# A change to a kernel

A Trainium2 kernel in raw Bass. Each change is traced through the code before it is run; then its result is given, and at the end why.

## The inputs

From the reference program:

~~~python
D_MODEL = 1024
BATCH = 1
SEQ = 256
DEPTH = 2
MIX_WIDTH = 1024
MIX_A = MIX_WIDTH // 2
MIX_B = MIX_WIDTH - MIX_A
MIX_C = MIX_WIDTH // 2
MIX_D = MIX_WIDTH - MIX_C
MLSTM_HEADS = 4
MLSTM_DH = MIX_A // MLSTM_HEADS
MLSTM_CHUNK = 64
LRU_HEADS = 4
LRU_DH = MIX_B // LRU_HEADS
LRU_CONV = 4
LRU_C = 8.0
S5_GROUP = 16
S5_GROUPS = MIX_C // S5_GROUP
S5_STATE = 64
GLA_HEADS = 4
GLA_DK = 64
GLA_DV = MIX_D // GLA_HEADS
GLA_GATE_RANK = 16
GLA_GATE_TEMP = 16.0
GLA_CHUNK = 64
N_EXPERTS = 64
TOP_K = 8
N_GROUPS = 8
TOPK_GROUPS = 4
D_EXPERT = 256
D_SHARED = 256
ROUTED_SCALE = 2.5
MOE_BLOCK = 128
N_EVEN = (DEPTH + 1) // 2
N_ODD = DEPTH // 2
ALPHA = (2.0 * DEPTH) ** 0.25
BETA = (8.0 * DEPTH) ** -0.25
EPS = 1e-5
F32 = jnp.float32
EVEN_SPLITS = [MIX_A, 2 * MIX_A, 3 * MIX_A, 4 * MIX_A, 4 * MIX_A + 2 * MLSTM_HEADS, 4 * MIX_A + 2 * MLSTM_HEADS + MIX_B]
EVEN_IN = 4 * MIX_A + 2 * MLSTM_HEADS + 2 * MIX_B
kernel_name = 'hybrid_mlstm_rglru_s5_gla_moe_deepnorm'
~~~

The reference program's inputs, by name, type and shape:

~~~text
x: float32 [1, 256, 1024]
ln1_w: float32 [2, 1024]
ln1_b: float32 [2, 1024]
ln2_w: float32 [2, 1024]
ln2_b: float32 [2, 1024]
w_out: float32 [2, 1024, 1024]
w_in_even: float32 [1, 1024, 3080]
mlstm_gate_b: float32 [1, 8]
mlstm_norm_w: float32 [1, 512]
lru_conv_w: float32 [1, 4, 512]
lru_conv_b: float32 [1, 512]
lru_wa: float32 [1, 4, 128, 128]
lru_ba: float32 [1, 512]
lru_wx: float32 [1, 4, 128, 128]
lru_bx: float32 [1, 512]
lru_lambda: float32 [1, 512]
w_in_odd: float32 [1, 1024, 2064]
s5_lam_re: float32 [1, 32, 64]
s5_lam_im: float32 [1, 32, 64]
s5_b_re: float32 [1, 32, 64, 16]
s5_b_im: float32 [1, 32, 64, 16]
s5_c_re: float32 [1, 32, 16, 64]
s5_c_im: float32 [1, 32, 16, 64]
s5_d: float32 [1, 512]
s5_log_dt: float32 [1, 32]
s5_glu_w: float32 [1, 512, 512]
s5_glu_b: float32 [1, 512]
gla_gate_w: float32 [1, 16, 256]
gla_gate_b: float32 [1, 256]
gla_norm_w: float32 [1, 512]
router_w: float32 [2, 1024, 64]
router_bias: float32 [2, 64]
exp_w_gate: float32 [2, 64, 1024, 256]
exp_w_up: float32 [2, 64, 1024, 256]
exp_w_down: float32 [2, 64, 256, 1024]
sh_w_gate: float32 [2, 1024, 256]
sh_w_up: float32 [2, 1024, 256]
sh_w_down: float32 [2, 256, 1024]
~~~

## The kernel

This version passes the check below. Parts that the changes do not touch are left out, as marked.

~~~python
import numpy as np
from contextlib import ExitStack
import concourse.bass as bass
from concourse import mybir
F32 = mybir.dt.float32
BF16 = mybir.dt.bfloat16
I32 = mybir.dt.int32
ALU = mybir.AluOpType
ACT = mybir.ActivationFunctionType
AX = mybir.AxisListType
P = 128
D = 1024
SEQ = 256
TT = SEQ // P
KC = D // P
NH = 4
DK = 64
LC = 64
NT = 16
NE = 64
NG = 8
TOPK = 8
TOPK_GROUPS = 4
DE = 256
JE = DE // P
CAP = 64
MAX_PASS = SEQ // CAP
NSLOT = 4
PAIRS = NE // 2
ALPHA = 4.0 ** 0.25
EPS = 1e-5
ROUTED_SCALE = 2.5
EW = KC * DE
BIG = 1e30
class Chain:
    def __init__(self, eng, sem):
        self.eng, self.sem, self.n = eng, sem, 0
    def link(self, ins):
        self.n += 1
        ins.then_inc(self.sem, 1)
        self.eng.wait_ge(self.sem, self.n)
class Banks:
    def __init__(self, tiles, full, done_a, done_d, jobs, fixed, turns=8):
        self.tiles, self.full_sem, self.done = tiles, full, {"a": done_a, "d": done_d}
        self.jobs, last, count, turn = {}, {}, {"a": 0, "d": 0}, 0
        for i, (name, reader) in enumerate(jobs):
            b = fixed[name] if name in fixed else turn % turns
            turn += name not in fixed
            if reader:
                count[reader] += 1
            self.jobs[name] = (b, i + 1, reader, count.get(reader, 0), last.get(b))
            last[b] = name
    def tile(self, name):
        return self.tiles[self.jobs[name][0]]
    def full(self, name):
        return self.full_sem, self.jobs[name][1]
    def read(self, name):
        _, _, reader, n, _ = self.jobs[name]
        return self.done[reader], n
    def wait_free(self, pe, name):
        before = self.jobs[name][4]
        if before:
            pe.wait_ge(*self.read(before))
def build(nc, A, out, stages=("mix0", "moe0", "mix1", "moe1")):
    ctx = ExitStack()
    with ctx:
        def sb(name, shape, dt=F32):
            return ctx.enter_context(nc.sbuf_tensor(name, shape, dt))
        def sem(name):
            return ctx.enter_context(nc.semaphore(name))
        def sems(prefix, names):
            return {n: sem(f"{prefix}{n}") for n in names.split()}
# ... lines 73 to 88 left out
        bank = [ctx.enter_context(nc.psum_tensor(f"bank{i}", [P, 512], F32)) for i in range(8)]
        onehot_f = sb("onehot", [P, 512])
        onehot = onehot_f[:, 0:2 * TT * CAP].bitcast(BF16).rearrange("p (u t a s) -> p u t a s", u=2, t=TT, a=2)
        gated = sb("gated_onehot", [P, 2, TT, 2, CAP])
        onehotT_f = sb("onehotT", [P, 2, TT, P])
        onehotT = onehotT_f[:, :, :, :].rearrange("p u t s -> p (u t s)")[:, 0:TT * P].bitcast(BF16)\
            .rearrange("p (u t s) -> p u t s", u=2, t=TT)
        slot_gate = sb("slot_gate", [P, 2])
        xg = sb("gathered_xT", [P, KC, 2 * CAP])
        sg = sb("silu_gate", [P, DE])
        hslot = sb("hidden", [P, DE])
        hm = sb("hiddenT", [P, JE, P])
        ysb = sb("expert_out", [P, D])
        h_rest = (ysb[:, :], xg[:, :, :].rearrange("p c s -> p (c s)"))
        rw = sb("router_w", [P, KC, NE])
        rbias = sb("router_bias", [P, NE])
        scores = sb("scores", [P, TT, NE])
# ... lines 106 to 113 left out
        gcmp2 = sb("gcmp2", [P, TT, NG, NG])
        grank = sb("grank", [P, TT, NG])
        best = sb("best", [P, TT, 8])
        argw = sb("decay_scores", [P, NH, SEQ + P])
        y_part = argw[:, :, :].rearrange("p h n -> p (h n)").bitcast(BF16).rearrange("p (i n) -> p i n", i=3)
        wsum = sb("wsum", [P, TT])
        rank = sb("rank", [P, TT, NE + 2])
        cw = sb("combine_w", [P, TT, NE + 2])
# ... lines 122 to 141 left out
        S = sems("s_", "x_loaded consts dve_chain act_chain pool_chain h_ready ring_used out_stored "
                 "ln_stats ln_std")
        LN = [sems(f"ln{k}_", "params") for k in range(4)]
        MO = [sems(f"moe{l}_", "router_in tA tD hT_a hT_d rank_next sh_gu sh_silu sh_hidden scores_psum scores "
                   "chosen rank_psum npass gather_lo gather_hi onehot gated pt_full pt_ready "
                   "xg_lo xg_hi gu_full silu hidden ht_full ht_ready y_lo_full y_hi_full y_lo y_hi "
                   "acc_full top_parts rest low_part y_rest y_parts") for l in range(2)]
        M0 = sems("m0_", "params full done_a done_d splus rows em xc lam_exp log_a a_t gain root "
                  "expd hstat hstd yhead y_lru out_full")
        M1 = sems("m1_", "cols params full done_a done_d zeros dt ang sine coef bbar step_re step_im cneg "
# ... lines 152 to 158 left out
        def ring_add(name, parts):
            ring.append((name, parts))
# ... lines 161 to 185 left out
        def slot_of(name):
            return wring[:, ring_no[name] % 2, :]
# ... lines 188 to 191 left out
        def ring_load(sp, n):
            if n >= 2:
                sp.wait_ge(S["ring_used"], n - 1)
            for off, c, w, src in ring[n][1]:
                sp.dma_start(wring[:, n % 2, off:off + c * w].rearrange("p (c w) -> p c w", w=w), src)\
                  .then_inc(ring_in[n % 2], 16)
        def ring_arrived(eng, name):
            n = ring_no[name]
            parts = sum(len(ring[m][1]) for m in range(n + 1) if m % 2 == n % 2)
            eng.wait_ge(ring_in[n % 2], 16 * parts)
        def ew_gu(s, c):
            return ew[:, s, 0:2 * EW].rearrange("p (w c f) -> p w c f", w=2, c=KC)[:, :, c, :]
        def ew_d(s):
            return ew[:, s, 2 * EW:3 * EW].rearrange("p (j n) -> p j n", j=JE)
        stage_no = {st: k for k, st in enumerate(stages)}
        block = ctx.enter_context(nc.Block())
        def wait_h(eng, st, t=TT - 1):
            k = stage_no[st]
            if k == 0:
                eng.wait_ge(S["x_loaded"], 16)
            else:
                eng.wait_ge(S["h_ready"], TT * (k - 1) + t + 1)
        def expert_load(sp, m, l, e, s):
            src_g = A["exp_w_gate"][l, e].rearrange("(p c) f -> p (c f)", c=KC)
            src_u = A["exp_w_up"][l, e].rearrange("(p c) f -> p (c f)", c=KC)
            sp.dma_start(ew[:, s, 0:EW], src_g).then_inc(m["gu_in"][s], 16)
            sp.dma_start(ew[:, s, EW:2 * EW], src_u).then_inc(m["gu_in"][s], 16)
        def down_src(l, e):
            return A["exp_w_down"][l, e].rearrange("(p j) n -> p (j n)", j=JE)
        def sp_ln_params(sp, k, w, b):
            if k:
                sp.wait_ge(S["h_ready"], TT * k)
            sp.dma_start(lnw[:, :], w.partition_broadcast(P)).then_inc(LN[k]["params"], 16)
            sp.dma_start(lnb[:, :], b.partition_broadcast(P)).then_inc(LN[k]["params"], 16)
        def sp_mix0(sp):
            k = stage_no["mix0"]
            for dst, src in ((wgate[:, :, 0:8], A["w_in_even"][0].rearrange("(p c) n -> p c n", c=KC)[:, :, 2048:2056]),
# ... lines 229 to 233 left out
                             (onehot_f[:, :],
                              A["mlstm_norm_w"][0].partition_broadcast(P))):
                sp.dma_start(dst, src).then_inc(M0["params"], 16)
            for name in ("xb0", "k0", "q0", "v0", "gb0", "o0", "out_b0", "out_a0"):
                ring_load(sp, ring_no[name])
            sp_ln_params(sp, k, A["ln1_w"][0], A["ln1_b"][0])
        def sp_mix1(sp):
            k = stage_no["mix1"]
            ring_load(sp, ring_no["u1"])
            if k:
                sp.wait_ge(MO[0]["acc_full"], TT)
            for dst, src in ((xg[:, :, :].rearrange("p c s -> p (c s)"), A["b_odd"]),
                             (wgate[:, :, :], A["w_in_odd"][0].rearrange("(p c) n -> p c n", c=KC)[:, :, 2048:2064]),
                             (gate_w[:, :], A["gla_gate_w"][0]),
                             (onehot_f[:, :],
                              A["gla_norm_w"][0].partition_broadcast(P))):
                sp.dma_start(dst, src).then_inc(M1["params"], 16)
            if k:
                sp.wait_ge(S["h_ready"], TT * k)
# ... lines 253 to 257 left out
        def first_load(sp, m, l, s):
            expert_load(sp, m, l, s, s)
            sp.dma_start(ew[:, s, 2 * EW:3 * EW], down_src(l, s)).then_inc(m["d_in"][s], 16)
        EARLY_SLOTS = (2, 1)
# ... lines 262 to 279 left out
            def group(base, it):
                for u in range(2):
                    sp.wait_ge(m["gu_full"], (base - 1) * 2 + u + 1)
                    for s in (2 * u, 2 * u + 1):
                        expert_load(sp, m, l, it * NSLOT + s, s)
                    sp.wait_ge(m["y_hi_full"], (base - 1) * 2 + u + 1)
                    for s in (2 * u, 2 * u + 1):
                        sp.dma_start(ew[:, s, 2 * EW:3 * EW], down_src(l, it * NSLOT + s)).then_inc(m["d_in"][s], 16)
# ... lines 288 to 295 left out
        def view(off, *shape, base=ws):
            n = int(np.prod(shape))
            v = base[:, off:off + n]
            if len(shape) == 2:
                v = v.rearrange("p (a b) -> p a b", a=shape[0])
            if len(shape) == 3:
                v = v.rearrange("p (a b c) -> p a b c", a=shape[0], b=shape[1])
            return v
        DH = 128
# ... lines 305 to 310 left out
        V = dict(views)
# ... lines 312 to 334 left out
        W = dict(views)
# ... lines 336 to 357 left out
        N_STEPS = 8
# ... lines 359 to 405 left out
        def pool_bbar(pool, chain):
            pool.wait_ge(M1["params"], 64)
            pool.wait_ge(M1["coef"], 1)
            cr = prm[:, 8, :].unsqueeze(2).broadcast_to([P, NT, 32])
            ci = prm[:, 9, :].unsqueeze(2).broadcast_to([P, NT, 32])
            nc.gpsimd.tensor_tensor(W["bbar"][:, 0], W["braw"][:, 0], cr, ALU.mult)
            nc.gpsimd.tensor_tensor(W["bbar"][:, 1], W["braw"][:, 1], cr, ALU.mult)
            nc.gpsimd.tensor_tensor(W["bbar"][:, 2], W["braw"][:, 1], ci, ALU.mult)
            chain.link(nc.gpsimd.tensor_tensor(W["bbar"][:, 3], W["braw"][:, 0], ci, ALU.mult))
            nc.gpsimd.tensor_tensor(W["bbar"][:, 0], W["bbar"][:, 0], W["bbar"][:, 2], ALU.subtract)
            nc.gpsimd.tensor_tensor(W["bbar"][:, 1], W["bbar"][:, 1], W["bbar"][:, 3], ALU.add).then_inc(M1["bbar"], 1)
        def pool_moe(pool, l):
            m = MO[l]
            for t in range(TT):
                pool.wait_ge(m["top_parts"], t + 1)
                nc.gpsimd.tensor_tensor(h_rest[t], h[:, t, :], h_part[l][0][:, t, :], ALU.subtract).then_inc(m["rest"], 1)
# ... lines 422 to 465 left out
        N_CONSTS = 8
        def channel_major(pe, B, w, name, i):
            B.wait_free(pe, f"{name}{i}")
            for a in range(2):
                for c in range(KC):
                    last = nc.tensor.matmul(B.tile(f"{name}{i}")[:, a * SEQ:(a + 1) * SEQ],
                                            w[:, c, (2 * i + a) * P:(2 * i + a + 1) * P], hT[:, c, :],
                                            start=(c == 0), stop=(c == KC - 1))
            last.then_inc(B.full_sem, 1)
            return last
        def token_major(pe, B, w, name, t):
            B.wait_free(pe, f"{name}{t}")
            for c in range(KC):
                last = nc.tensor.matmul(B.tile(f"{name}{t}")[:, :], hT[:, c, t * P:(t + 1) * P], w[:, c, :],
                                        start=(c == 0), stop=(c == KC - 1))
            last.then_inc(B.full_sem, 1)
        def ring_view(name, chunks=KC):
            return slot_of(name).rearrange("p (c n) -> p c n", c=chunks)
        def ring_done(pe, B, name):
            pe.wait_ge(*B.full(name))
            pe.sem_inc(S["ring_used"], 1)
        def pe_transposes(pe, B, st):
            for t in range(TT):
                wait_h(pe, st, t)
                for b in range(4):
                    for c in (2 * b, 2 * b + 1):
                        last = nc.tensor.transpose(B.tile(f"T{b}")[:, (c % 2) * SEQ + t * P:(c % 2) * SEQ + (t + 1) * P],
                                                   h[:, t, :].rearrange("p (q c) -> p c q", c=KC)[:, c, :],
                                                   ident[:, :])
                    if t == TT - 1:
                        last.then_inc(B.full_sem, 1)
            for b in range(4):
                pe.wait_ge(*B.read(f"T{b}"))
        def pe_out(pe, B, l, mixT, part, out_full=None):
# ... lines 500 to 514 left out
        def pe_mix0(pe):
            B = B0
# ... lines 517 to 519 left out
            for g in range(2):
                for c in range(KC):
                    last = nc.tensor.matmul(B.tile("gates")[0:NH, g * SEQ:(g + 1) * SEQ], wgate[:, c, g * NH:(g + 1) * NH],
# ... lines 523 to 532 left out
            for i, row in enumerate((0, 5)):
                for t in range(TT):
                    last = nc.tensor.transpose(B.tile("cols")[:, (i * TT + t) * NH:(i * TT + t + 1) * NH],
                                               rows[:, row, t * P:(t + 1) * P], ident[0:NH, 0:NH])
            last.then_inc(B.full_sem, 1)
            for i in range(2):
                B.wait_free(pe, f"bc{i}")
                for a in range(2):
                    last = nc.tensor.matmul(B.tile(f"bc{i}")[:, a * SEQ:(a + 1) * SEQ], sel[:, 2 * i + a, :],
# ... lines 542 to 544 left out
            for name, w in (("r", wa_v), ("i", wx_v)):
                for i in range(2):
                    B.wait_free(pe, f"{name}{i}")
                    for a in range(2):
                        last = nc.tensor.matmul(B.tile(f"{name}{i}")[:, a * SEQ:(a + 1) * SEQ], w[:, 2 * i + a, :],
# ... lines 550 to 556 left out
            for hd in range(NH):
                B.wait_free(pe, f"S{hd}")
                nc.tensor.matmul(B.tile(f"S{hd}")[:, 0:SEQ], V["kT"][:, hd, 0:P], V["qT"][:, hd, :], start=True, stop=True)
                nc.tensor.matmul(B.tile(f"S{hd}")[:, SEQ:SEQ + P], V["kT"][:, hd, P:SEQ], V["qT"][:, hd, P:SEQ],
# ... lines 561 to 566 left out
            for hd in range(NH):
                B.wait_free(pe, f"N{hd}")
                pe.wait_ge(*B.read(f"S{hd}"))
                acc = B.tile(f"N{hd}")
# ... lines 571 to 586 left out
        def pe_mix1(pe):
            B = B1
# ... lines 589 to 591 left out
            for c in range(KC):
                last = nc.tensor.matmul(B.tile("low")[0:16, 0:SEQ], wgate[:, c, :], hT[:, c, :],
# ... lines 594 to 601 left out
            for a in range(2):
                last = nc.tensor.matmul(B.tile("ga")[:, a * SEQ:(a + 1) * SEQ], gate_w[:, a * P:(a + 1) * P],
# ... lines 604 to 606 left out
            for w in range(2):
                B.wait_free(pe, f"bT{w}")
                for q in range(4):
                    last = nc.tensor.transpose(B.tile(f"bT{w}")[:, q * P:(q + 1) * P],
# ... lines 611 to 614 left out
            def inputs(tiles):
                for i in tiles:
                    q, j = i // 4, 32 * (i % 4)
                    B.wait_free(pe, f"bu{i}")
                    for w in range(2):
                        last = nc.tensor.matmul(B.tile(f"bu{i}")[:, w * SEQ:(w + 1) * SEQ], W["bT"][j:j + 32, w, q, :],
                                                W["uT"][j:j + 32, q, :], start=True, stop=True)
                    last.then_inc(B.full_sem, 1)
            def outputs(tiles):
                for i in tiles:
                    q, j = i // 4, 32 * (i % 4)
                    pe.wait_ge(M1["x"], i + 1)
                    for w in range(2):
                        last = nc.tensor.matmul(bank[6 + q // 2][j:j + 32, (q % 2) * SEQ:(q % 2 + 1) * SEQ],
                                                W["craw"][:, w, i, :], W["x"][:, i % 4, w, :], start=(w == 0), stop=(w == 1))
                    last.then_inc(M1["y5"], 1)
# ... lines 631 to 645 left out
            for hh in range(2):
                B.wait_free(pe, f"att{hh}")
                for pr in range(2):
                    for t in range(TT):
                        last = nc.tensor.matmul(B.tile(f"att{hh}")[:, (2 * pr + t) * P:(2 * pr + t + 1) * P],
# ... lines 651 to 655 left out
            for pr in range(2):
                for t in range(TT):
                    last = nc.tensor.transpose(B.tile("keT")[:, (2 * pr + t) * P:(2 * pr + t + 1) * P],
# ... lines 659 to 664 left out
            for c in range(3):
                t, lo = c // 2, (c % 2) * LC
                B.wait_free(pe, f"U{c}")
                for hd in range(NH):
                    last = nc.tensor.matmul(B.tile(f"U{c}")[:, hd * P:(hd + 1) * P],
# ... lines 670 to 679 left out
            for t in range(TT):
                B.wait_free(pe, f"o{t}")
                for hd in range(NH):
                    dst = B.tile(f"o{t}")[:, hd * P:(hd + 1) * P]
# ... lines 684 to 701 left out
            for i in range(2):
                B.wait_free(pe, f"gl{i}")
                for a in range(2):
                    for q in range(4):
                        last = nc.tensor.matmul(B.tile(f"gl{i}")[:, a * SEQ:(a + 1) * SEQ],
# ... lines 707 to 716 left out
        def pe_head_transposes(pe, B):
            for i in range(2):
                B.wait_free(pe, f"yT{i}")
                for a in range(2):
                    for t in range(TT):
                        last = nc.tensor.transpose(B.tile(f"yT{i}")[:, a * SEQ + t * P:a * SEQ + (t + 1) * P],
                                                   hbuf[:, t, (2 * i + a) * P:(2 * i + a + 1) * P], ident[:, :])
                last.then_inc(B.full_sem, 1)
            for i in range(2):
                pe.wait_ge(*B.read(f"yT{i}"))
        def pe_transpose_h(pe, l):
            m = MO[l]
            for t in range(TT):
                wait_h(pe, f"moe{l}", t)
                for c in range(KC):
                    last = nc.tensor.transpose(bank[4 + c // 2][:, (c % 2) * SEQ + t * P:(c % 2) * SEQ + (t + 1) * P],
                                               h[:, t, :].rearrange("p (q c) -> p c q", c=KC)[:, c, :],
                                               ident[:, :])
                    if c % 2 == 1 and t == TT - 1:
                        last.then_inc(m["tA"] if (c // 2) % 2 == 0 else m["tD"], 1)
        def pe_moe(pe, l):
# ... lines 738 to 764 left out
            def scatter(par, done):
                for t in range(TT):
                    for n in range(2):
                        for i in range(3):
                            last = nc.tensor.matmul(bank[2 * t + n][:, :], onehotT[:, par, t, :],
                                                    y_part[:, i, n * 512:(n + 1) * 512], start=False,
                                                    stop=(done and i == 2), skip_group_check=True)
                    if done:
                        last.then_inc(m["acc_full"], 1)
            def gather(par):
                for t in range(TT):
                    last = nc.tensor.transpose(bank[6][:, t * P:(t + 1) * P],
                                               gated[:, par, t, :, :].rearrange("p a s -> p (a s)"), ident[:, :])
                last.then_inc(m["pt_full"], 1)
                for c in range(KC):
                    for t in range(TT):
                        for i in range(3):
                            last = nc.tensor.matmul(bank[4 + c // 4][:, (c % 4) * P:(c % 4 + 1) * P],
                                                    h_part[l][i][:, t, :].rearrange("p (q c) -> p c q", c=KC)[:, c, :],
                                                    onehot[:, par, t, :, :].rearrange("p a s -> p (a s)"),
                                                    start=(t == 0 and i == 0), stop=(t == TT - 1 and i == 2))
                    if c == KC // 2 - 1:
                        last.then_inc(m["gather_lo"], 1)
                last.then_inc(m["gather_hi"], 1)
            pe.wait_ge(m["low_part"], TT)
            pe.wait_ge(m["gated"], 1)
            gather(0)
# ... lines 792 to 803 left out
            with pe.Fori(0, npass) as ps:
                with pe.Fori(0, NE // NSLOT) as it:
                    for u in range(2):
# ... lines 807 to 809 left out
                        pe.wait_ge(m["xg_hi"], n + 1)
                        pe.wait_ge(m["pt_ready"], n + 2)
                        for a in range(2):
                            pe.wait_ge(m["gu_in"][2 * u + a], 32 * g + 32)
# ... lines 814 to 819 left out
                        last.then_inc(m["gu_full"], 1)
                        pe.wait_ge(m["y_parts"], n + 1)
                        scatter(1 - u, False)
                        pe.wait_ge(m["hidden"], n + 1)
# ... lines 824 to 833 left out
                        for half, b, free, full in ((0, 4, "xg_lo", "y_lo_full"), (1, 5, "xg_hi", "y_hi_full")):
# ... lines 835 to 841 left out
                            last.then_inc(m[full], 1)
            pe.wait_ge(m["y_parts"], npass * PAIRS + 1)
            scatter(1, True)
        sh_silu = resid[:, 0, :].rearrange("p (w j t) -> p w j t", w=2, j=JE)[:, 0]
        shid = resid[:, 0, :].rearrange("p (w j t) -> p w j t", w=2, j=JE)[:, 1]
        @block.tensor
        def _(pe):
            pe.wait_ge(S["consts"], N_CONSTS)
            for st in stages:
                if st == "mix0":
                    pe_mix0(pe)
                if st == "mix1":
                    pe_mix1(pe)
                if st.startswith("moe"):
                    pe_moe(pe, int(st[-1]))
        def act_copies(act, B, name, dst):
            act.wait_ge(*B.full(name))
            nc.scalar.copy(dst, B.tile(name)[:, :].rearrange("p (a t) -> p a t", a=2)).then_inc(B.done["a"], 1)
        def act_mix0(act, chain):
            B = B0
# ... lines 862 to 868 left out
            chain.link(nc.scalar.activation(lamb[:, 0, :], cols0[:, 28:32], ACT.Abs))
            nc.scalar.activation(lamb[:, 0, :], lamb[:, 0, :], ACT.Exp, scale=-1.0).then_inc(M0["lam_exp"], 1)
            for i in range(2):
                act_copies(act, B, f"xb{i}", V["xbp"][:, 2 * i:2 * i + 2, 3:SEQ + 3])
            act.wait_ge(M0["rows"], 1)
            nc.scalar.activation(rows[:, 5, :], rows[:, 5, :], ACT.Exp, scale=-1.0).then_inc(M0["em"], 1)
            for name, dst in (("k", V["kT"]), ("q", V["qT"])):
                for i in range(2):
                    act_copies(act, B, f"{name}{i}", dst[:, 2 * i:2 * i + 2, :])
            for name, dst, col in (("r", V["rg"], 20), ("i", V["ig"], 24)):
                for i in range(2):
                    act.wait_ge(*B.full(f"{name}{i}"))
                    for a in range(2):
                        last = nc.scalar.activation(dst[:, 2 * i + a, :], B.tile(f"{name}{i}")[:, a * SEQ:(a + 1) * SEQ],
                                                    ACT.Sigmoid, bias=cols0[:, col + 2 * i + a:col + 2 * i + a + 1])
                    last.then_inc(B.done["a"], 1)
            for t in range(TT):
                act.wait_ge(*B.full(f"v{t}"))
                nc.scalar.copy(V["v1"][:, t, :, 0:DH], B.tile(f"v{t}")[:, :].rearrange("p (h n) -> p h n", h=NH))\
                  .then_inc(B.done["a"], 1)
            for hd in range(NH):
                act.wait_ge(*B.read(f"bc{hd // 2}"))
                nc.scalar.activation(argw[:, hd, :], argw[:, hd, :], ACT.Exp).then_inc(M0["expd"], 1)
            act.wait_ge(M0["log_a"], 1)
            nc.scalar.activation(abuf, V["rg"], ACT.Exp)
            nc.scalar.activation(tbuf, V["rg"], ACT.Tanh).then_inc(M0["a_t"], 1)
            for i in range(2):
                act.wait_ge(*B.full(f"gb{i}"))
                nc.scalar.activation(V["gg"][:, 2 * i:2 * i + 2, :], B.tile(f"gb{i}")[:, :].rearrange("p (a t) -> p a t", a=2),
                                     ACT.Gelu_apprx_tanh).then_inc(B.done["a"], 1)
            act.wait_ge(M0["gain"], 1)
            nc.scalar.activation(tbuf, tbuf, ACT.Sqrt).then_inc(M0["root"], 1)
            for t in range(TT):
                act.wait_ge(*B.full(f"o{t}"))
                nc.scalar.activation(V["og"][:, t, :], B.tile(f"o{t}")[:, :], ACT.Sigmoid).then_inc(B.done["a"], 1)
            act_head_norm(act, M0)
            act_copies(act, B, "yT0", V["mixT"][:, 0:2, :])
        def act_s5_params(act):
            act.wait_ge(M1["cols"], 16)
            nc.scalar.activation(prm[:, 0, :], cols1[:, 32:48], ACT.Exp).then_inc(M1["dt"], 1)
            act.wait_ge(M1["ang"], 1)
            nc.scalar.activation(prm[:, 1, :], prm[:, 1, :], ACT.Exp)
            nc.scalar.activation(prm[:, 4, :], prm[:, 3, :], ACT.Sin, scale=0.5)
            nc.scalar.activation(prm[:, 5, :], prm[:, 3, :], ACT.Sin).then_inc(M1["sine"], 1)
        def act_mix1(act, chain):
            B = B1
# ... lines 915 to 917 left out
            nc.scalar.copy(lowT[:, :], B.tile("low")[0:16, 0:SEQ]).then_inc(B.done["a"], 1)
            for i in range(2):
                act_copies(act, B, f"u{i}", W["uT"][:, 2 * i:2 * i + 2, :])
            for w in range(2):
                act.wait_ge(*B.full(f"bT{w}"))
                nc.scalar.copy(W["bT"][:, w, :, :], B.tile(f"bT{w}")[:, :].rearrange("p (q n) -> p q n", q=4))\
                  .then_inc(B.done["a"], 1)
            act.wait_ge(*B.read("ga"))
            chain.link(nc.scalar.activation(W["e1"], W["la"], ACT.Abs))
# ... lines 927 to 930 left out
            nc.scalar.activation(W["e2"], W["bc"], ACT.Exp, scale=-1.0 / 16)
            nc.scalar.activation(W["e3"], W["e3"], ACT.Exp, scale=1.0 / 16).then_inc(M1["decays"], 1)
            for t in range(TT):
                act.wait_ge(*B.full(f"v{t}"))
                nc.scalar.copy(W["v"][:, t, :], B.tile(f"v{t}")[:, :]).then_inc(B.done["a"], 1)
            act.wait_ge(M1["zeros"], 1)
            for hh in range(2):
                act.wait_ge(*B.full(f"att{hh}"))
                for b in range(2):
                    lo, hi = b * LC, (b + 1) * LC
                    src = B.tile(f"att{hh}")[lo:hi, :].rearrange("p (r t s) -> p r t s", r=2, t=TT)
                    for pr in range(2):
                        last = nc.scalar.copy(W["att"][lo:hi, 2 * pr + hh, :, lo:hi], src[:, pr, :, lo:hi])
                last.then_inc(B.done["a"], 1)
            act_copies(act, B, "keT", W["ke_tok"])
            for t in range(TT):
                act.wait_ge(*B.full(f"r{t}"))
                nc.scalar.activation(W["og"][:, t, :], B.tile(f"r{t}")[:, :], ACT.Silu).then_inc(B.done["a"], 1)
# ... lines 949 to 954 left out
            for i in range(2):
                act.wait_ge(*B.full(f"gl{i}"))
                for a in range(2):
                    q = 2 * i + a
                    last = nc.scalar.activation(W["mixT"][:, q, :], B.tile(f"gl{i}")[:, a * SEQ:(a + 1) * SEQ], ACT.Sigmoid,
                                                bias=cols1[:, 52 + q:53 + q])
                last.then_inc(B.done["a"], 1)
        def act_head_norm(act, M):
            act.wait_ge(S["consts"], N_CONSTS)
            act.wait_ge(M["hstat"], 1)
            nc.scalar.activation(hrs[:, :, :], hmv[:, :, :, 1], ACT.Sqrt, bias=epsc[:, 0:1]).then_inc(M["hstd"], 1)
        def act_moe(act, l, chain):
# ... lines 967 to 971 left out
            for t in range(TT):
                nc.scalar.copy(h_part[l][0][:, t, :], h[:, t, :]).then_inc(m["top_parts"], 1)
            act.wait_ge(m["scores_psum"], 1)
            nc.scalar.activation(scores[:, :, :], bank[6][:, 0:TT * NE].rearrange("p (t e) -> p t e", t=TT),
                                 ACT.Sigmoid).then_inc(m["scores"], 1)
            for t in range(TT):
                act.wait_ge(m["rest"], t + 1)
                nc.scalar.copy(h_part[l][1][:, t, :], h_rest[t]).then_inc(m["top_parts"], 1)
            act.wait_ge(m["sh_gu"], 1)
            nc.scalar.activation(sh_silu, bank[0][:, :].rearrange("p (j t) -> p j t", j=JE), ACT.Silu)\
# ... lines 982 to 984 left out
            def gathered(n):
                act.wait_ge(m["gather_lo"], n)
                nc.scalar.copy(xg[:, 0:4, :], bank[4][:, :].rearrange("p (c s) -> p c s", c=4)).then_inc(m["xg_lo"], 1)
            gathered(1)
            with act.Fori(0, npass) as ps:
                with act.Fori(0, NE // NSLOT) as it:
                    for u in range(2):
                        n = ps * PAIRS + it * 2 + u
                        act.wait_ge(m["gu_full"], n + 1)
                        nc.scalar.activation(sg[:, :], bank[6][:, 0:DE], ACT.Silu).then_inc(m["silu"], 1)
                        gathered(n + 2)
                        act.wait_ge(m["y_hi_full"], n + 1)
                        for dst in (ysb[:, 512:1024], y_part[:, 0, 512:1024]):
                            last = nc.scalar.activation(dst, bank[5][:, :], ACT.Copy, scale=slot_gate[:, u:u + 1])
                        last.then_inc(m["y_hi"], 1)
        def act_ln(act, k):
            act.wait_ge(S["consts"], N_CONSTS)
            for t in range(TT):
                act.wait_ge(S["ln_stats"], TT * k + t + 1)
                nc.scalar.activation(rstd[:, t:t + 1], mv[:, t, 1:2], ACT.Sqrt, bias=epsc[:, 0:1])\
                  .then_inc(S["ln_std"], 1)
        @block.scalar
        def _(act):
            chain = Chain(act, S["act_chain"])
            if "mix1" in stages:
                act_s5_params(act)
            for st in stages:
                if st == "mix0":
                    act_mix0(act, chain)
                if st == "mix1":
                    act_mix1(act, chain)
                if st.startswith("moe"):
                    act_moe(act, int(st[-1]), chain)
                act_ln(act, stage_no[st])
# ... lines 1019 to 1039 left out
        def dve_copies(dve, B, name, dst):
            dve.wait_ge(*B.full(name))
            nc.vector.tensor_copy(dst, B.tile(name)[:, :].rearrange("p (a t) -> p a t", a=2)).then_inc(B.done["d"], 1)
        def dve_mix0(dve, chain):
            B = B0
# ... lines 1045 to 1050 left out
            nc.vector.tensor_scalar(rows[:, 0, :], B.tile("gates")[0:NH, 0:SEQ], cols0[0:NH, 32:33], None, ALU.add)
            nc.vector.tensor_scalar(rows[:, 1, :], B.tile("gates")[0:NH, SEQ:2 * SEQ], cols0[0:NH, 33:34], None, ALU.add)\
              .then_inc(B.done["d"], 1)
            dve.wait_ge(*B.read("gates"))
            dve.wait_ge(M0["splus"], 1)
# ... lines 1056 to 1061 left out
            chain.link(nc.vector.tensor_tensor(rows[:, 5, :], rows[:, 3, :], rows[:, 4, :], ALU.add))
            nc.vector.tensor_scalar(rows[:, 4, :], rows[:, 4, :], -1.0, None, ALU.mult).then_inc(M0["rows"], 1)
            dve.wait_ge(M0["lam_exp"], 1)
            L = lamb
# ... lines 1066 to 1091 left out
            nc.vector.tensor_copy(gcol[:, :, :, :], B.tile("cols")[:, 0:16].rearrange("p (i t h) -> p i t h", i=2, t=TT))\
              .then_inc(B.done["d"], 1)
            dve.wait_ge(*B.read("cols"))
            for hd in range(NH):
# ... lines 1096 to 1098 left out
                nc.vector.scalar_tensor_tensor(out=argw[:, hd, 0:SEQ], in0=B.tile(name)[:, off:off + SEQ],
                                               scalar=gcol[:, 0, 0, hd:hd + 1], in1=maskc[:, :],
                                               op0=ALU.add, op1=ALU.min)
                last = nc.vector.scalar_tensor_tensor(out=argw[:, hd, SEQ:SEQ + P],
                                                      in0=B.tile(name)[:, off + P:off + SEQ],
                                                      scalar=gcol[:, 0, 1, hd:hd + 1], in1=maskc[:, 0:P],
                                                      op0=ALU.add, op1=ALU.min)
                if hd % 2 == 1:
                    last.then_inc(B.done["d"], 1)
            dve.wait_ge(*B.read("r1"))
            nc.vector.tensor_tensor(V["rg"], V["rg"], L[:, 4, :].unsqueeze(2).broadcast_to([P, NH, SEQ]), ALU.mult)\
              .then_inc(M0["log_a"], 1)
            for hd in range(NH):
                dve.wait_ge(*B.full(f"S{hd}"))
                dve.wait_ge(M0["expd"], hd + 1)
                nc.vector.scalar_tensor_tensor(out=argw[:, hd, :], in0=B.tile(f"S{hd}")[:, 0:SEQ + P],
                                               scalar=DH ** -0.5, in1=argw[:, hd, :], op0=ALU.mult, op1=ALU.mult)\
                  .then_inc(B.done["d"], 1)
            dve.wait_ge(M0["a_t"], 1)
            chain.link(nc.vector.tensor_scalar(V["rg"], tbuf, -1.0, 1.0, ALU.mult, ALU.add))
# ... lines 1119 to 1131 left out
            for hd in range(NH):
                dve.wait_ge(*B.full(f"N{hd}"))
                acc = B.tile(f"N{hd}")
# ... lines 1135 to 1140 left out
                for t in range(TT):
                    last = nc.vector.tensor_scalar(hbuf[:, t, hd * DH:(hd + 1) * DH], acc[:, t * SEQ:t * SEQ + DH],
                                                   rden[:, hd, t:t + 1], None, ALU.mult)
                last.then_inc(B.done["d"], 1)
            dve.wait_ge(*B.read("N3"))
            dve_head_norm(dve, chain, M0, True)
# ... lines 1147 to 1151 left out
        def dve_s5_params(dve, chain):
            p = prm
            lr, li = cols1[:, 0:16], cols1[:, 16:32]
            dve.wait_ge(M1["cols"], 16)
            dve.wait_ge(M1["dt"], 1)
            nc.vector.tensor_tensor(p[:, 1, :], lr, p[:, 0, :], ALU.mult)
            chain.link(nc.vector.tensor_tensor(p[:, 2, :], li, p[:, 0, :], ALU.mult))
# ... lines 1159 to 1187 left out
        def dve_mix1(dve, chain):
            B = B1
# ... lines 1190 to 1208 left out
            for a in range(2):
                last = nc.vector.tensor_scalar(W["la"][:, a, :], B.tile("ga")[:, a * SEQ:(a + 1) * SEQ],
# ... lines 1211 to 1221 left out
            nc.vector.tensor_tensor(W["e3"].rearrange("p a (c s) -> p (a c) s", s=LC),
                                    by_chunk[:, :, LC - 1:LC].broadcast_to([P, 2 * SEQ // LC, LC]), by_chunk,
                                    ALU.subtract).then_inc(M1["gla_last"], 1)
            dve.wait_ge(M1["step_re"], N_STEPS + 1)
            dve.wait_ge(M1["step_im"], N_STEPS + 1)
            def scan_tile(i):
# ... lines 1228 to 1233 left out
                bu = B.tile(f"bu{i}")[:, :].rearrange("p (w t) -> p w t", w=2)
                c = W["cos"][:, i, :].unsqueeze(1).broadcast_to([P, 2, SEQ])
                sn = W["sin"][:, i, :].unsqueeze(1).broadcast_to([P, 2, SEQ])
                nc.vector.tensor_tensor(W["m1"], bu, c, ALU.mult)
                nc.vector.tensor_tensor(W["m2"], bu, sn, ALU.mult).then_inc(B.done["d"], 1)
                dve.wait_ge(*B.read(f"bu{i}"))
                nc.vector.tensor_tensor(zin[:, 0, :], W["m1"][:, 0, :], W["m2"][:, 1, :], ALU.add)
# ... lines 1241 to 1249 left out
            k_ps = B.tile("qk1")[:, :].rearrange("p (a t) -> p a t", a=2)
            nc.vector.scalar_tensor_tensor(out=W["qd"], in0=B.tile("qk0")[:, :].rearrange("p (a t) -> p a t", a=2),
                                           scalar=DK ** -0.5, in1=W["e1"], op0=ALU.mult, op1=ALU.mult)\
              .then_inc(B.done["d"], 1)
            nc.vector.tensor_tensor(W["ki"], k_ps, W["e2"], ALU.mult).then_inc(M1["ki"], 1)
            nc.vector.tensor_tensor(W["ke"], k_ps, W["e3"], ALU.mult).then_inc(B.done["d"], 1)
            for i in range(4, 13):
                scan_tile(i)
            dve.wait_ge(M1["zeros"], 1)
            for c in range(3):
                dve.wait_ge(*B.full(f"U{c}"))
                for hd in range(NH):
                    lo = (hd % 2) * DK
                    new = W["state"][lo:lo + DK, c, hd, :]
                    add = B.tile(f"U{c}")[lo:lo + DK, hd * P:(hd + 1) * P]
                    if c == 0:
                        last = nc.vector.tensor_copy(new, add)
                    else:
                        end = c * LC + LC - 1
                        last = nc.vector.scalar_tensor_tensor(out=new, in0=W["state"][lo:lo + DK, c - 1, hd, :],
                                                              scalar=W["e1"][lo:lo + DK, hd // 2, end:end + 1], in1=add,
                                                              op0=ALU.mult, op1=ALU.add)
                last.then_inc(B.done["d"], 1)
                dve.wait_ge(*B.read(f"U{c}"))
            for i in range(13, 16):
                scan_tile(i)
            for t in range(TT):
                dve.wait_ge(*B.full(f"o{t}"))
                nc.vector.tensor_copy(hbuf[:, t, :], B.tile(f"o{t}")[:, :]).then_inc(B.done["d"], 1)
# ... lines 1279 to 1285 left out
            for q in range(4):
                last = nc.vector.scalar_tensor_tensor(out=W["gT"][:, q, :], in0=W["uT"][:, q, :], scalar=cols1[:, 48 + q:49 + q],
                                                      in1=B.tile(f"y{q // 2}")[:, (q % 2) * SEQ:(q % 2 + 1) * SEQ],
                                                      op0=ALU.mult, op1=ALU.add)
                if q % 2:
                    last.then_inc(B.done["d"], 1)
            dve.wait_ge(*B.read("gl1"))
            nc.vector.tensor_tensor(W["mixT"][:, 0:4, :], W["mixT"][:, 0:4, :], W["gT"], ALU.mult).then_inc(M1["y_s5"], 1)
# ... lines 1294 to 1320 left out
        def dve_route(dve, l, chain):
# ... lines 1322 to 1368 left out
            for t in range(TT):
                dve.wait_ge(m["top_parts"], TT + t + 1)
                last = nc.vector.tensor_tensor(h_part[l][2][:, t, :], h_rest[t], h_part[l][1][:, t, :], ALU.subtract)
                last.then_inc(m["low_part"], 1)
            dve.wait_ge(m["low_part"], TT)
            dve.wait_ge(m["rank_psum"], 1)
            chain.link(nc.vector.tensor_reduce(cnt[0:1, 0:1], bank[7][0:1, 2 * NE:3 * NE], AX.X, ALU.max))
# ... lines 1376 to 1387 left out
        def dve_moe(dve, l, chain):
# ... lines 1389 to 1391 left out
                nc.vector.tensor_copy(hT[:, 2 * b:2 * b + 2, :], bank[4 + b][:, :].rearrange("p (c t) -> p c t", c=2))\
                  .then_inc(m["hT_d"], 1)
            dve_route(dve, l, chain)
            nc.vector.memset(onehotT[:, 1, :, :], 0.0).then_inc(m["pt_ready"], 1)
            nc.vector.memset(y_part, 0.0).then_inc(m["y_parts"], 1)
            dve.wait_ge(m["npass"], 1)
            npass = dve.value_load(npass_i[0:1, 0:1], min_val=1, max_val=MAX_PASS)
            slots = iota[:, :].unsqueeze(1).unsqueeze(1).broadcast_to([P, TT, 2, CAP])
            def select(par, e, n):
                nc.vector.tensor_tensor(onehot[:, par, :, :, :], slots,
                                        rank[:, :, bass.ds(e, 2)].unsqueeze(3).broadcast_to([P, TT, 2, CAP]),
                                        ALU.is_equal).then_inc(m["onehot"], 1)
                dve.wait_ge(m["onehot"], n)
                nc.vector.tensor_tensor(gated[:, par, :, :, :], onehot[:, par, :, :, :],
                                        cw[:, :, bass.ds(e, 2)].unsqueeze(3).broadcast_to([P, TT, 2, CAP]),
                                        ALU.mult).then_inc(m["gated"], 1)
            def gathered(par, n):
                dve.wait_ge(m["pt_full"], n)
                nc.vector.tensor_reduce(slot_gate[:, par:par + 1], bank[6][:, 0:TT * P], AX.X, ALU.add)
                nc.vector.tensor_scalar(onehotT[:, par, :, :], bank[6][:, 0:TT * P].rearrange("p (t s) -> p t s", t=TT),
                                        0.0, None, ALU.not_equal).then_inc(m["pt_ready"], 1)
                dve.wait_ge(m["gather_hi"], n)
                nc.vector.tensor_copy(xg[:, 4:8, :], bank[5][:, :].rearrange("p (c s) -> p c s", c=4))\
                  .then_inc(m["xg_hi"], 1)
# ... lines 1416 to 1421 left out
            with dve.Fori(0, npass) as ps:
                with dve.Fori(0, NE // NSLOT) as it:
                    for u in range(2):
# ... lines 1425 to 1431 left out
                          .then_inc(m["ht_ready"], 1)
                        gathered(1 - u, n + 2)
                        dve.wait_ge(m["y_lo_full"], n + 1)
                        for dst in (ysb[:, 0:512], y_part[:, 0, 0:512]):
                            last = nc.vector.tensor_scalar(dst, bank[4][:, :], slot_gate[:, u:u + 1], None, ALU.mult)
                        last.then_inc(m["y_lo"], 1)
                        dve.wait_ge(m["y_lo"], n + 1)
                        dve.wait_ge(m["y_hi"], n + 1)
                        nc.vector.tensor_tensor(ysb[:, :], ysb[:, :], y_part[:, 0, :], ALU.subtract)\
                          .then_inc(m["y_rest"], 1)
                        dve.wait_ge(m["y_rest"], 2 * n + 1)
                        nc.vector.tensor_copy(y_part[:, 1, :], ysb[:, :]).then_inc(m["y_rest"], 1)
                        dve.wait_ge(m["y_rest"], 2 * n + 2)
                        nc.vector.tensor_tensor(y_part[:, 2, :], ysb[:, :], y_part[:, 1, :], ALU.subtract)\
                          .then_inc(m["y_parts"], 1)
                nc.vector.tensor_scalar(rank[:, :, :], rank[:, :, :], float(CAP), None, ALU.subtract)\
                  .then_inc(m["rank_next"], 1)
                dve.wait_ge(m["rank_next"], ps + 1)
# ... lines 1450 to 1464 left out
_INS = ["x", "ln1_w", "ln1_b", "ln2_w", "ln2_b", "w_out", "w_in_even", "w_in_odd", "mlstm_norm_w", "gla_norm_w",
        "lru_wa", "lru_wx", "s5_glu_w", "gla_gate_w", "router_w", "router_bias",
        "exp_w_gate", "exp_w_up", "exp_w_down", "sh_w_gate", "sh_w_up", "sh_w_down"]
STAGES = ("mix0", "moe0", "mix1", "moe1")
def packed(inputs):
    def chans(a):
        a = np.asarray(a)
        return a.reshape(-1, P).T
# ... lines 1473 to 1486 left out
    def by_state(re, im):
        m = np.zeros((P, 2, NT, 32), np.float32)
        for w, a in enumerate((re, im)):
            a = a.reshape(NT, 2, 64, 16)
            for g in range(2):
                m[g * 64:(g + 1) * 64, w, :, g * 16:(g + 1) * 16] = a[:, g].transpose(1, 0, 2)
        return m.reshape(P, -1)
# ... lines 1494 to 1496 left out
def kernel(**inputs):
# ... lines 1498 to 1503 left out
    for name, a in given.items():
        arrays[f"in_{name}"] = a
        A[name] = nc.dram_tensor(f"in_{name}", a.shape, mybir.dt.from_np(a.dtype), kind="ExternalInput").ap()
    out = nc.dram_tensor("out_0", (1, SEQ, D), F32, kind="ExternalOutput").ap()
# ... lines 1508 to 1511 left out
~~~

## The check

Each version is built for the chip and then run in the instruction-level simulator with its race detector on. The run must end, and the outputs must be finite and agree with the reference within bounds. A version can fail by a data race, a semaphore race, a deadlock, NaN or inf, wrong values, a read of memory that it has not written, or a refusal by the build. The simulator fills memory that was never written with NaN and refuses most reads of bytes that still belong to an earlier tile.

## Change 1, to the kernel above

~~~diff
--- before.py
+++ after.py
@@ -4,6 +4,7 @@
 from concourse import mybir
 F32 = mybir.dt.float32
 BF16 = mybir.dt.bfloat16
+FR = mybir.dt.float32r
 I32 = mybir.dt.int32
 ALU = mybir.AluOpType
 ACT = mybir.ActivationFunctionType
@@ -66,6 +67,8 @@
     with ctx:
         def sb(name, shape, dt=F32):
             return ctx.enter_context(nc.sbuf_tensor(name, shape, dt))
+        def next_offset():
+            return -(-nc.sbuf_base // 32) * 32
         def sem(name):
             return ctx.enter_context(nc.semaphore(name))
         def sems(prefix, names):
@@ -90,15 +93,17 @@
         onehot_f = sb("onehot", [P, 512])
         onehot = onehot_f[:, 0:2 * TT * CAP].bitcast(BF16).rearrange("p (u t a s) -> p u t a s", u=2, t=TT, a=2)
         gated = sb("gated_onehot", [P, 2, TT, 2, CAP])
+        onehotT_at = next_offset()
         onehotT_f = sb("onehotT", [P, 2, TT, P])
-        onehotT = onehotT_f[:, :, :, :].rearrange("p u t s -> p (u t s)")[:, 0:TT * P].bitcast(BF16)\
-            .rearrange("p (u t s) -> p u t s", u=2, t=TT)
+        onehotT = nc.alloc_sbuf_tensor_at("onehotT_r", [P, 2, TT, P], FR, offset=onehotT_at)
         slot_gate = sb("slot_gate", [P, 2])
         xg = sb("gathered_xT", [P, KC, 2 * CAP])
         sg = sb("silu_gate", [P, DE])
         hslot = sb("hidden", [P, DE])
         hm = sb("hiddenT", [P, JE, P])
+        y_low_at = next_offset()
         ysb = sb("expert_out", [P, D])
+        y_low = nc.alloc_sbuf_tensor_at("y_low", [P, D], FR, offset=y_low_at)
         h_rest = (ysb[:, :], xg[:, :, :].rearrange("p c s -> p (c s)"))
         rw = sb("router_w", [P, KC, NE])
         rbias = sb("router_bias", [P, NE])
@@ -114,8 +119,9 @@
         gcmp2 = sb("gcmp2", [P, TT, NG, NG])
         grank = sb("grank", [P, TT, NG])
         best = sb("best", [P, TT, 8])
+        y_top_at = next_offset()
         argw = sb("decay_scores", [P, NH, SEQ + P])
-        y_part = argw[:, :, :].rearrange("p h n -> p (h n)").bitcast(BF16).rearrange("p (i n) -> p i n", i=3)
+        y_top = nc.alloc_sbuf_tensor_at("y_top", [P, D], FR, offset=y_top_at)
         wsum = sb("wsum", [P, TT])
         rank = sb("rank", [P, TT, NE + 2])
         cw = sb("combine_w", [P, TT, NE + 2])
@@ -145,7 +151,7 @@
         MO = [sems(f"moe{l}_", "router_in tA tD hT_a hT_d rank_next sh_gu sh_silu sh_hidden scores_psum scores "
                    "chosen rank_psum npass gather_lo gather_hi onehot gated pt_full pt_ready "
                    "xg_lo xg_hi gu_full silu hidden ht_full ht_ready y_lo_full y_hi_full y_lo y_hi "
-                   "acc_full top_parts rest low_part y_rest y_parts") for l in range(2)]
+                   "acc_full top_parts rest low_part y_parts") for l in range(2)]
         M0 = sems("m0_", "params full done_a done_d splus rows em xc lam_exp log_a a_t gain root "
                   "expd hstat hstd yhead y_lru out_full")
         M1 = sems("m1_", "cols params full done_a done_d zeros dt ang sine coef bbar step_re step_im cneg "
@@ -765,10 +771,10 @@
             def scatter(par, done):
                 for t in range(TT):
                     for n in range(2):
-                        for i in range(3):
+                        for part in (y_top, y_low):
                             last = nc.tensor.matmul(bank[2 * t + n][:, :], onehotT[:, par, t, :],
-                                                    y_part[:, i, n * 512:(n + 1) * 512], start=False,
-                                                    stop=(done and i == 2), skip_group_check=True)
+                                                    part[:, n * 512:(n + 1) * 512], start=False,
+                                                    stop=(done and part is y_low), skip_group_check=True)
                     if done:
                         last.then_inc(m["acc_full"], 1)
             def gather(par):
@@ -994,9 +1000,8 @@
                         nc.scalar.activation(sg[:, :], bank[6][:, 0:DE], ACT.Silu).then_inc(m["silu"], 1)
                         gathered(n + 2)
                         act.wait_ge(m["y_hi_full"], n + 1)
-                        for dst in (ysb[:, 512:1024], y_part[:, 0, 512:1024]):
-                            last = nc.scalar.activation(dst, bank[5][:, :], ACT.Copy, scale=slot_gate[:, u:u + 1])
-                        last.then_inc(m["y_hi"], 1)
+                        nc.scalar.activation(y_top[:, 512:1024], bank[5][:, :], ACT.Copy, scale=slot_gate[:, u:u + 1])\
+                          .then_inc(m["y_hi"], 1)
         def act_ln(act, k):
             act.wait_ge(S["consts"], N_CONSTS)
             for t in range(TT):
@@ -1392,8 +1397,9 @@
                 nc.vector.tensor_copy(hT[:, 2 * b:2 * b + 2, :], bank[4 + b][:, :].rearrange("p (c t) -> p c t", c=2))\
                   .then_inc(m["hT_d"], 1)
             dve_route(dve, l, chain)
-            nc.vector.memset(onehotT[:, 1, :, :], 0.0).then_inc(m["pt_ready"], 1)
-            nc.vector.memset(y_part, 0.0).then_inc(m["y_parts"], 1)
+            nc.vector.memset(onehotT[:, 1, :, :].bitcast(F32), 0.0).then_inc(m["pt_ready"], 1)
+            nc.vector.memset(y_top[:, :].bitcast(F32), 0.0)
+            nc.vector.memset(y_low[:, :].bitcast(F32), 0.0).then_inc(m["y_parts"], 1)
             dve.wait_ge(m["npass"], 1)
             npass = dve.value_load(npass_i[0:1, 0:1], min_val=1, max_val=MAX_PASS)
             slots = iota[:, :].unsqueeze(1).unsqueeze(1).broadcast_to([P, TT, 2, CAP])
@@ -1432,18 +1438,16 @@
                           .then_inc(m["ht_ready"], 1)
                         gathered(1 - u, n + 2)
                         dve.wait_ge(m["y_lo_full"], n + 1)
-                        for dst in (ysb[:, 0:512], y_part[:, 0, 0:512]):
-                            last = nc.vector.tensor_scalar(dst, bank[4][:, :], slot_gate[:, u:u + 1], None, ALU.mult)
-                        last.then_inc(m["y_lo"], 1)
+                        nc.vector.tensor_scalar(y_top[:, 0:512], bank[4][:, :], slot_gate[:, u:u + 1], None, ALU.mult)\
+                          .then_inc(m["y_lo"], 1)
                         dve.wait_ge(m["y_lo"], n + 1)
+                        nc.vector.scalar_tensor_tensor(out=y_low[:, 0:512], in0=bank[4][:, :],
+                                                       scalar=slot_gate[:, u:u + 1], in1=y_top[:, 0:512],
+                                                       op0=ALU.mult, op1=ALU.subtract)
                         dve.wait_ge(m["y_hi"], n + 1)
-                        nc.vector.tensor_tensor(ysb[:, :], ysb[:, :], y_part[:, 0, :], ALU.subtract)\
-                          .then_inc(m["y_rest"], 1)
-                        dve.wait_ge(m["y_rest"], 2 * n + 1)
-                        nc.vector.tensor_copy(y_part[:, 1, :], ysb[:, :]).then_inc(m["y_rest"], 1)
-                        dve.wait_ge(m["y_rest"], 2 * n + 2)
-                        nc.vector.tensor_tensor(y_part[:, 2, :], ysb[:, :], y_part[:, 1, :], ALU.subtract)\
-                          .then_inc(m["y_parts"], 1)
+                        nc.vector.scalar_tensor_tensor(out=y_low[:, 512:1024], in0=bank[5][:, :],
+                                                       scalar=slot_gate[:, u:u + 1], in1=y_top[:, 512:1024],
+                                                       op0=ALU.mult, op1=ALU.subtract).then_inc(m["y_parts"], 1)
                 nc.vector.tensor_scalar(rank[:, :, :], rank[:, :, :], float(CAP), None, ALU.subtract)\
                   .then_inc(m["rank_next"], 1)
                 dve.wait_ge(m["rank_next"], ps + 1)
~~~

### Trace

1. The hunks in order.
- `FR = mybir.dt.float32r` is added.
- `next_offset()` rounds `nc.sbuf_base` up to 32.
- `onehotT` becomes a float32r tensor `onehotT_r`, [P, 2, TT, P], placed over `onehotT_f`.
- `y_low`, float32r [P, D], is placed over `ysb`.
- `y_top`, float32r [P, D], is placed over `argw` and replaces `y_part`.
- Semaphore `y_rest` is dropped.
- `scatter` runs two float32r matmuls per bank (banks 0 to 3) instead of three bf16 ones.
- ScalarE writes only `y_top[:, 512:1024]` from `bank[5]`, with `y_hi`.
- The memsets go through `.bitcast(F32)` onto `onehotT[:, 1]`, `y_top`, `y_low`.
- VectorE writes `y_top[:, 0:512]`, then both halves of `y_low` from `bank[4]` and `bank[5]`; `y_parts` rides on the last instruction.

2. Sizes of the aliases, per partition. `onehotT_r` is 2·2·128·4 = 2048 bytes, the size of `onehotT_f`. `y_low` is 4096 bytes, the size of `ysb`. `y_top` is 4096 bytes inside `argw`, which has 4·384·4 = 6144. No space is added, provided `sb` places each tensor at the offset `next_offset()` computes; the allocator is not printed.

3. First writes under the new names. `y_top` and `y_low` are set whole by memsets before `y_parts` reaches 1. `onehotT[:, 1]` is set before `pt_ready` reaches 1. `onehotT[:, par]` is written in `gathered`. Trip n = 0, u = 0 runs `scatter(1, False)` behind `pt_ready >= 2` and `y_parts >= 1`: it reads the zeroed `onehotT[:, 1]`, or the one `gathered(1, 2)` writes later. That second write waits on `pt_full >= 2`, from a later TensorE instruction; the place of `gather` in the loop is left out. Every read has a writer under its own name.

4. Do the memsets overrun earlier users of the bytes? `y_low` covers `h_rest[0]`, which is `ysb`. GpSimd writes it (`rest`), ScalarE reads it (`top_parts` 3), and VectorE reads it behind `dve.wait_ge(m["top_parts"], TT + t + 1)`. Then `dve.wait_ge(m["low_part"], TT)` in `dve_route` stands before the memset, so all three have completed. `y_top` covers bytes that the `y_part` memset covered, after mix0's last use of `argw`; the stage wait in `dve_moe` is left out. `onehotT[:, 1]` now spans bytes 1024 to 2047 of `onehotT_f`; other users of those bytes, if any, are not traced here.

5. Going the other way: in layer 1 GpSimd writes `ysb` under its old name. It waits on `top_parts` of layer 1, which follows a whole stage after layer 0's final `scatter(1, True)`, and it writes before it is read.

6. Who read `bank[5]` after the down matmuls before the change? Only ScalarE, between `act.wait_ge(m["y_hi_full"], n + 1)` and `y_hi`. `bank[4]` was read only by VectorE, finished at `y_lo`. Now VectorE reads `bank[4]` once more after `y_lo` is raised, and `bank[5]` after `dve.wait_ge(m["y_hi"], n + 1)`. In trip n the only signal after these two reads is `y_parts`, going to n + 2.

7. Are the new reads ordered after their writers and apart from ScalarE? The `bank[5]` read follows `y_hi >= n + 1`, which follows `y_hi_full >= n + 1`: the matmuls and ScalarE's read have both completed. ScalarE's read of `bank[4]` in `gathered(n + 2)` raises `xg_lo`, listed as the "free" semaphore for bank 4 in `(0, 4, "xg_lo", "y_lo_full")`, ahead of the down matmuls. The reads of `y_top` follow `y_lo` and `y_hi`. This side holds.

8. Who writes banks 4 and 5 next? `gather` writes `bank[4 + c // 4]` with `start=(t == 0 and i == 0)`. In trip n ScalarE runs `gathered(n + 2)` after `gu_full >= n + 1` and before `y_hi_full >= n + 1`, and the down matmuls reuse the same banks. So gather number n + 2 lies in trip n, ahead of the down matmuls. The next writer after VectorE's new reads of trip n is gather number n + 3, in trip n + 1.

9. What stands before that gather on TensorE? The printed order of a trip is: waits on `xg_hi`, `pt_ready`, `gu_in`; left-out lines 814 to 819; `gu_full`; `pe.wait_ge(m["y_parts"], n + 1)`; `scatter(1 - u, False)`; `pe.wait_ge(m["hidden"], n + 1)`; left-out lines 824 to 833; the down matmuls. `gather` begins with transposes into `bank[6][:, 0:256]`, and the gate product sits in `bank[6][:, 0:DE]`, read by the Silu after `gu_full`. The transposes therefore cannot come before `gu_full` of the same trip without the gate matmuls overwriting them, or the reverse: before the gate matmuls, `pt_ready >= n + 2` is met by the memset plus gathers 1 to n + 1, so gather n + 2 is not yet consumed there. VectorE calls `gathered(1 - u, n + 2)` after `ht_ready`, which agrees with a gather after `hidden`. That places it in lines 824 to 833, behind the `y_parts` wait.

10. Counts. Trip 0: VectorE's last read raises `y_parts` to 2. Trip 1 waits for `y_parts >= 2`, then gather 3 writes banks 4 and 5. Trip 15 raises it to 17; trip 16 waits for 17. Last trip of one pass, n = 31, raises it to 33; `npass * PAIRS + 1` = 33 guards `scatter(1, True)`. The increment sits on the later of the two VectorE instructions; the Trainium skill, "PSUM — Partial Sum Buffer", calls the VectorE queue strict FIFO. The banks are free when the gather starts.

11. May `y_top` and `y_low` be rewritten while `scatter` of trip n reads them? Writers wait on `y_lo_full` or `y_hi_full >= n + 1`, raised by matmuls issued after that scatter. The same page states that matmuls start and complete in program order, so the reads are done.

12. Waits lost with the removed block: two `y_rest` waits, guarding read-after-write among three deleted instructions. The two new `scalar_tensor_tensor` write disjoint halves and read nothing the other writes. `slot_gate[:, u]` is next written two gathers on, in trip n + 1, behind `pt_full`, which follows `y_parts >= n + 2`.

13. Legality. Each new VectorE instruction other than the memsets has one PSUM tensor input, and its SBUF operands start at partition 0. Each matmul has both operands float32r and 512 columns into one bank. Its operands are produced as float32r by compute, or zeroed through an F32 view. Whether the build accepts a memset through that view, or a float32r `in1`, the Trainium skill does not say; this stays open.

14. Values. `onehotT` holds 0 or 1. `y_low` is gate·y minus the stored `y_top`, so the two parts sum to the gated output up to the rounding of the small remainder. Accumulation keeps `start=False` onto banks 0 to 3.

15. Weighing. No printed line yields a certain fault. The riskiest new access is VectorE's late read of banks 4 and 5 against the next gather; `pe.wait_ge(m["y_parts"], n + 1)` closes it by the placement derived in step 9. A build refusal over float32r operands is the second risk. The version should pass.

Verdict before the run: it passes the check (chance of passing: 66 in 100).

### Result

The version passed the check. It also gave the right result on a Trainium2 chip.

## Why change 1 passed

A near version was refused at a read of bytes that still belonged to another tensor:

~~~text
RuntimeError: Attempt to read data for sbuf tensor onehotT_r_49 (id: 25) accessed memory that's potentially conflicting with
  - onehotT (line 69, 
~~~

From that version to this one:

~~~diff
--- before.py
+++ after.py
@@ -1398,7 +1398,7 @@
                   .then_inc(m["hT_d"], 1)
             dve_route(dve, l, chain)
-            nc.vector.memset(onehotT_f[:, 1, :, :], 0.0).then_inc(m["pt_ready"], 1)
-            nc.vector.memset(argw[:, :, :].rearrange("p h n -> p (h n)")[:, 0:D], 0.0)
-            nc.vector.memset(ysb[:, :], 0.0).then_inc(m["y_parts"], 1)
+            nc.vector.memset(onehotT[:, 1, :, :].bitcast(F32), 0.0).then_inc(m["pt_ready"], 1)
+            nc.vector.memset(y_top[:, :].bitcast(F32), 0.0)
+            nc.vector.memset(y_low[:, :].bitcast(F32), 0.0).then_inc(m["y_parts"], 1)
             dve.wait_ge(m["npass"], 1)
             npass = dve.value_load(npass_i[0:1, 0:1], min_val=1, max_val=MAX_PASS)
~~~

The change puts three float32r tensors (`onehotT_r`, `y_low`, `y_top`) on bytes that also belong to `onehotT_f`, `ysb` and `argw`. The first `scatter(1 - u, False)` reads `onehotT[:, 1]`, `y_top` and `y_low` before the loop has written them, so the memsets are the writes that it must see.

The deciding rule comes from the check and the message: most reads are refused while the bytes were last written under another tensor's name. The line that keeps it right is `nc.vector.memset(onehotT[:, 1, :, :].bitcast(F32), 0.0)`, which writes under the name that the matmul reads, and the memsets on `y_top` and `y_low` do likewise.

The near version zeroed the same bytes through `onehotT_f[:, 1, :, :]`, `argw` and `ysb`. Its message names a read of `onehotT_r_49` conflicting with `onehotT`, the name under which `onehotT_f` is allocated. The reader is likely the first scatter matmul. The printed part of the message names no other pair, so the same refusal for `y_top` and `y_low` is likely but not shown. The near version zeroes identical bytes behind identical semaphores, so harm on a chip is not indicated (not run).

The trace in hindsight. Step 3 decided it: each alias is written under its own name before the first read. Step 15 does not name this among its risks, which are the bank reads and a build refusal over float32r operands.

Step 4 is true but incomplete on `y_top`: in layer 1 an earlier user is also layer 0's scatter, under the same name.

Steps 2, 4 and 9 rested on left-out lines: the allocator, the stage wait, the place of `gather`. The pass settles step 13: the build accepts the memset through the F32 view and the float32r `in1`. No race was reported on banks 4 and 5, consistent with step 9.

To carry over. When a change lays a new tensor over an existing one with `alloc_sbuf_tensor_at`, check that every byte first read under the new name, zero fills included, was last written under that name, since the simulator refuses most reads otherwise.
